# A change to a kernel

A Trainium2 kernel in raw Bass. Each change is traced through the code before it is run; then its result is given, and at the end why.

## The inputs

From the reference program:

~~~python
D_MODEL = 2048
BATCH = 1
SEQ = 512
DEPTH = 1
DEC_BATCH = 8
DEC_SEQ = 4
PAST_LEN = 2048
PAGE_SIZE = 128
N_HEADS = 8
N_KV_HEADS = 4
Q_PER_KV = N_HEADS // N_KV_HEADS
HEAD_DIM = 64
ROT_DIM = HEAD_DIM // 4
ROPE_THETA = 500000.0
Q_BLOCK = 128
ATT_WIDTH = N_HEADS * 2 * HEAD_DIM
KV_WIDTH = N_KV_HEADS * 2 * HEAD_DIM
LRU_WIDTH = 1024
LRU_BLOCKS = 8
LRU_BLOCK_W = LRU_WIDTH // LRU_BLOCKS
CONV_W = 4
LRU_C = 8.0
N_KEYS = 128
N_EXPERTS = N_KEYS * N_KEYS
PEER_HEADS = 8
PEER_TOPK = 16
PEER_KEY_DIM = 256
PEER_HALF = PEER_KEY_DIM // 2
PEER_POS_BLOCK = 128
RMS_EPS = 1e-6
OFF_Q = ATT_WIDTH
OFF_K = OFF_Q + KV_WIDTH
OFF_V = OFF_K + KV_WIDTH
OFF_L = OFF_V + LRU_WIDTH
OFF_GA = OFF_L + D_MODEL
IN_WIDTH = OFF_GA + D_MODEL
kernel_name = 'hybrid_diffattn_rglru_peer_step'
F32 = jnp.float32
~~~

The reference program's inputs, by name, type and shape:

~~~text
x_prompt: float32 [1, 512, 2048]
x_sample: float32 [8, 4, 2048]
cache_k: float32 [1, 160, 128, 4, 128]
cache_v: float32 [1, 160, 128, 4, 128]
state_conv: float32 [1, 8, 3, 1024]
state_h: float32 [1, 8, 1024]
page_table: int32 [8, 16]
norm1_g: float32 [1, 2048]
w_in: float32 [1, 2048, 7168]
lambda_q1: float32 [1, 64]
lambda_k1: float32 [1, 64]
lambda_q2: float32 [1, 64]
lambda_k2: float32 [1, 64]
subln_g: float32 [1, 128]
conv_w: float32 [1, 4, 1024]
conv_b: float32 [1, 1024]
lru_wa: float32 [1, 8, 128, 128]
lru_ba: float32 [1, 1024]
lru_wx: float32 [1, 8, 128, 128]
lru_bx: float32 [1, 1024]
lru_lambda: float32 [1, 1024]
w_att_up: float32 [1, 1024, 2048]
w_lru_up: float32 [1, 1024, 2048]
w_out: float32 [1, 2048, 2048]
norm2_g: float32 [1, 2048]
peer_wq: float32 [1, 2048, 2048]
peer_k1: float32 [1, 128, 128]
peer_k2: float32 [1, 128, 128]
peer_u: float32 [1, 16384, 2048]
peer_v: float32 [1, 16384, 2048]
final_g: float32 [2048]
~~~

## The kernel

This version passes the check below. Parts that the changes do not touch are left out, as marked.

~~~python
from contextlib import ExitStack, contextmanager
import numpy as np
import concourse.bass as bass
from concourse import mybir
F32 = mybir.dt.float32
I32 = mybir.dt.int32
U32 = mybir.dt.uint32
ALU = mybir.AluOpType
ACT = mybir.ActivationFunctionType
AX = mybir.AxisListType
P = 128
D = 2048
DC = D // P
SEQ, NB, NT = 512, 8, 4
TB = SEQ // P
NS = NB * NT
T = SEQ + NS
HALF = T // 2
NH, NG, HD = 8, 4, 64
AC = NH
LW, LB = 1024, 8
CW = 4
PAST, PAGE = 2048, 128
# ... lines 24 to 28 left out
HC = 256
COL_Q, COL_K, COL_V, COL_L, COL_GA, COL_GL = 0, 1024, 1536, 2048, 3072, 5120
NEG = -1e30
C_ID, C_CAUSAL, C_NEW, C_COMB, C_CS, C_ISC, C_REP, C_IOTA, C_ONE, C_PAGE, C_SEL, C_TOK = (
    0, 128, 256, 384, 448, 528, 530, 562, 578, 706, 707, 723)
C_END = 727
def shape_constants():
# ... lines 36 to 39 left out
    bb, g, comp, r, t = p // 64, p // 16 % 4, p // 8 % 2, p // 4 % 2, p % 4
# ... lines 41 to 60 left out
class Steps:
    def __init__(self, eng, sem):
        self.eng, self.sem, self.base, self.n = eng, sem, 0, 0
    def did(self, ins):
        ins.then_inc(self.sem, 1)
        self.n += 1
        return ins
    def settle(self):
        self.eng.wait_ge(self.sem, self.base + self.n)
# ... lines 70 to 77 left out
def build_trunk(nc, io):
    with ExitStack() as ctx:
# ... lines 80 to 83 left out
        PS = ctx.enter_context(nc.psum_tensor("PS", [P, 8, 512], F32))
        def at(off, words, spec=None, **dims):
            assert off + words <= AREA
            v = area[:, off:off + words]
            return v.rearrange(spec, **dims) if spec else v
        W_AT, X_AT, A_AT, L_AT, M_AT = 0, 16384, 25088, 29440, 33792
        R_AT = M_AT + 8704
        K_AT = AREA - 1500
        W = at(W_AT, 16384, "p (s k n) -> p s k n", s=4, k=DC)
        xnT = at(X_AT, DC * T, "p (k t) -> p k t", k=DC)
        attT = at(A_AT, AC * T, "p (h t) -> p h t", h=AC)
        lruT = at(L_AT, LB * T, "p (n t) -> p n t", n=LB)
        mT = at(M_AT, DC * T, "p (k t) -> p k t", k=DC)
        const = at(K_AT, C_END)
        ident, causal = const[:, C_ID:C_ID + P], const[:, C_CAUSAL:C_CAUSAL + P]
# ... lines 99 to 109 left out
        csel = small(1)
# ... lines 111 to 125 left out
        steps_v = Steps(nc.vector, sem("vector_steps"))
        steps_g = Steps(nc.gpsimd, sem("pool_steps"))
        held = {e.engine: sem(f"held_{n}") for n, e in enumerate((nc.vector, nc.scalar, nc.gpsimd, nc.tensor, nc.sync))}
        def settle_apart(steps):
            wait_apart(steps.eng, steps.sem, steps.base + steps.n)
        def wait_apart(eng, s, value):
            eng.wait_ge(s, value)
            eng.sem_inc(held[eng.engine], 1)
        out_done = sem("out_done")
        outs = [0]
        def store(eng, dst, src):
            eng.dma_start(dst, src).then_inc(out_done, 16)
# ... lines 138 to 148 left out
        def transposed_norm(k, src, dstT, gcol):
            nbank = 4 * 5
            def squares(act):
                if k == 0:
                    act.wait_ge(s_spl[3], 1)
                for tb in range(5):
# ... lines 155 to 158 left out
                    act.activation(junk[:rows(tb), tb % 2, :], src[:rows(tb), tb, :], ACT.Square,
                                   accum_out=ssq[:rows(tb), tb:tb + 1]).then_inc(s_sq, 1)
# ... lines 161 to 172 left out
            def scale(v):
                v.wait_ge(s_sq, 5 * (k + 1))
                v.tensor_scalar(rstd, ssq, 1.0 / D, EPS, ALU.mult, ALU.add).then_inc(s_ms, 1)
# ... lines 176 to 201 left out
            return squares, evac_scalar, scale, scale_block, evac_vector, turn
# ... lines 203 to 207 left out
        def load_gates(sp_, a, n):
            for m, name in enumerate(("lru_wa", "lru_wx")):
                sp_.dma_start(wab[:, a, m, :], io[name].rearrange("l n i j -> (l n) i j")[n]).then_inc(s_wab[a], 16)
        squares, evac_scalar, scale, scale_block, evac_vector, turn = transposed_norm(0, xs, xnT, 0)
        xp = io["x_prompt"][0].rearrange("(b p) d -> b p d", p=P)
        xsm = io["x_sample"].rearrange("b t d -> (b t) d")
        with nc.Block() as block:
            @block.sync
            def _(sp_):
                for tb in range(5):
                    sp_.dma_start(xs[:rows(tb), tb, :], xp[tb] if tb < TB else xsm).then_inc(s_x[tb], 16)
                    if tb == 0:
                        sp_.dma_start(const, io["const"]).then_inc(s_const, 16)
# ... lines 221 to 228 left out
            def _(act):
# ... lines 230 to 232 left out
                for r, name in enumerate(("conv_b", "lru_ba", "lru_bx", "lru_lambda")):
                    act.dma_start(prm[36 + r:37 + r, :], io[name]).then_inc(s_prm, 16)
                for r, name in enumerate(("lambda_q1", "lambda_k1", "lambda_q2", "lambda_k2")):
# ... lines 236 to 240 left out
                act.activation(lam2, stats[:, 0:2], ACT.Exp).then_inc(s_lame, 1)
                evac_scalar(act)
            @block.vector
            def _(v):
                v.memset(ssq, 1.0).then_inc(s_spl[3], 1)
                scale(v)
                v.wait_ge(s_lamq, 64)
                for a in range(2):
                    ins = v.tensor_tensor_reduce(lamp[:, a, :], lamq[:, 2 * a, :], lamq[:, 2 * a + 1, :], 1.0, 0.0,
                                                 ALU.mult, ALU.add, stats[:, a:a + 1])
# ... lines 251 to 261 left out
            def _(pe):
                pe.wait_ge(s_const, 16)
                pe.wait_ge(s_prm, 16 * 10)
                pe.transpose(PS[:, 7, 0:33], gains[0:33, :], ident[0:33, 0:33]).then_inc(s_gT, 1)
                for n in range(LB):
                    ins = pe.transpose(PS[:, 6, 40 * n:40 * n + 40], prm[0:40, n * P:(n + 1) * P], ident[0:40, 0:40])
# ... lines 268 to 271 left out
        vn = at(41472, 5 * 512, "p (b n) -> p b n", b=5)
        xlP = at(44032, LB * 515, "p (n t) -> p n t", n=LB)
        xlS = at(48152, LB * NB * 7, "p (n b j) -> p n b j", n=LB, b=NB)
# ... lines 275 to 281 left out
        hx = at(A_AT + 3248, NB)
# ... lines 283 to 287 left out
        def b_t(ap):
            return ap.rearrange("p (b t) -> p b t", b=NB)
        with nc.Block() as block:
            @block.sync
            def _(sp_):
# ... lines 293 to 298 left out
                with sp_.Fori(1, 4) as i:
                    for a in range(2):
# ... lines 301 to 303 left out
                        for m, name in enumerate(("lru_wa", "lru_wx")):
# ... lines 305 to 308 left out
            def _(pe):
# ... lines 310 to 324 left out
                with pe.Fori(0, 4) as i:
                    for a in range(2):
# ... lines 327 to 337 left out
                        for m in range(2):
                            pe.matmul(PS[:, 6 + m, :], wab[:, a, m, :], xc[:, a, 0:SEQ], start=True, stop=True)
                            ins = pe.matmul(PS[:, m, 0:NS], wab[:, a, m, :], xc[:, a, SEQ:T], start=True, stop=True)
                        ins.then_inc(s_gate, 1)
            @block.scalar
            def _(act):
                act.wait_ge(s_spl[0], 1)
                act.activation(sp[:, 1, :], sp[:, 0, :], ACT.Exp, scale=-1.0).then_inc(s_spl[1], 1)
                for n in range(LB):
# ... lines 347 to 349 left out
                    act.activation(xlP[:, n, 3 + HALF:515], PS[:, (2 * n + 1) % 4, 0:SEQ - HALF], ACT.Copy)
                    act.activation(xlS[:, n, :, 3:7], b_t(PS[:, (2 * n + 1) % 4, SEQ - HALF:HALF]),
                                   ACT.Copy).then_inc(s_xle, 1)
                def turn2(i, v_part):
                    for a in range(2):
                        for tb in range(5):
                            k = 5 * a + tb
                            wait_apart(act, s_qkv, i * 10 + k + 1)
                            if v_part:
                                dst = vn[:rows(tb), tb, HC * a:HC * (a + 1)]
                            else:
                                dst = qk[:rows(tb), tb, bass.ds(i * 512 + HC * a, HC)]
                            act.activation(dst, PS[:rows(tb), 4 + k % 2, 0:HC], ACT.Copy).then_inc(s_qkve, 1)
                        act.wait_ge(s_gate, i * 2 + a + 1)
                        for m, dst in ((0, rg), (1, ig)):
                            act.activation(dst[:, a, 0:SEQ], PS[:, 6 + m, :], ACT.Sigmoid, bias=pnb[:, a, 5 + m:6 + m])
                            ins = act.activation(dst[:, a, SEQ:T], PS[:, m, 0:NS], ACT.Sigmoid,
                                                 bias=pnb[:, a, 5 + m:6 + m])
                        ins.then_inc(s_sig, 1)
                        act.wait_ge(s_la, i * 2 + a + 1)
                        act.activation(av, rg[:, a, :], ACT.Exp)
                        act.activation(th, rg[:, a, :], ACT.Tanh, scale=-1.0).then_inc(s_ab, 1)
# ... lines 372 to 378 left out
            def _(v):
# ... lines 380 to 382 left out
                steps_v.did(v.tensor_scalar(neglam, neglam, -LAM_INIT, None, ALU.add))
                steps_v.settle()
                steps_v.did(v.scalar_tensor_tensor(csel, const[:, C_ISC + 1:C_ISC + 2], neglam,
                                                   const[:, C_ISC:C_ISC + 1], ALU.mult, ALU.add))
                v.wait_ge(s_pt, 16)
                steps_v.did(v.tensor_tensor(ptm.rearrange("p (b g) -> p b g", b=NB), pt.rearrange("p (b g) -> p b g", b=NB),
                                            const[:, C_SEL:C_SEL + 16].unsqueeze(1).broadcast_to([P, NB, 16]), ALU.mult))
                steps_v.settle()
                steps_v.did(v.tensor_reduce(ptf[:, 0, :], ptm.rearrange("p (b g) -> p b g", b=NB), AX.X, ALU.add))
                steps_v.settle()
                steps_v.did(v.tensor_scalar(ptf[:, 1, :], ptf[:, 0, :], 16.0, const[:, C_PAGE:C_PAGE + 1],
                                            ALU.mult, ALU.add))
                steps_v.settle()
                steps_v.did(v.tensor_scalar(ptf[:, 2, :], ptf[:, 1, :], 1.0, None, ALU.add))
                steps_v.settle()
                steps_v.did(v.tensor_copy(rowidx[:, 0:NB], ptf[:, 1, :]))
                steps_v.did(v.tensor_copy(rowidx[:, NB:2 * NB], ptf[:, 2, :]))
# ... lines 400 to 405 left out
                steps_v.did(v.tensor_scalar(sp[:, 2, :], sp[:, 1, :], 2.0, None, ALU.add))
                steps_v.settle()
                steps_v.did(v.reciprocal(sp[:, 2, :], sp[:, 2, :]))
# ... lines 409 to 413 left out
                steps_v.did(v.tensor_scalar(sp[:, 4, :], sp[:, 3, :], 1.0 / 17, 1.0 / 15, ALU.mult, ALU.add))
                for k in range(13, 0, -2):
# ... lines 416 to 418 left out
                    steps_v.did(v.tensor_scalar(sp[:, 4, :], sp[:, 4, :], 1.0 / k, None, ALU.add))
# ... lines 420 to 422 left out
                steps_v.did(v.tensor_tensor(sp[:, 6, :], sp[:, 5, :], sp[:, 7, :], ALU.add))
# ... lines 424 to 427 left out
                v.tensor_copy(xlS[:, :, :, 0:3], prmT[:, :, 0:24].rearrange("p n (b j) -> p n b j", b=NB)).then_inc(s_pad, 1)
                v.wait_ge(s_pad, 1)
                v.wait_ge(s_xle, 16)
                with steps_v.loop(4, 2 * 19) as i:
                    for a in range(2):
# ... lines 433 to 436 left out
                        xs_in = [xlP[:, bass.ds(n, 1), j:j + SEQ] for j in range(CW)]
                        xs_smp = [xlS[:, bass.ds(n, 1), :, j:j + NT].rearrange("p a b t -> p (a b) t") for j in range(CW)]
                        oP, oS = xc[:, a, 0:SEQ].unsqueeze(1), b_t(xc[:, a, SEQ:T])
                        steps_v.did(v.tensor_scalar(oP, xs_in[0], pnb[:, a, 0:1], pnb[:, a, 4:5], ALU.mult, ALU.add))
                        steps_v.did(v.tensor_scalar(oS, xs_smp[0], pnb[:, a, 0:1], pnb[:, a, 4:5], ALU.mult, ALU.add))
                        for j in range(1, CW):
                            steps_v.settle()
                            if j < CW - 1:
                                steps_v.did(v.scalar_tensor_tensor(oP, xs_in[j], pnb[:, a, j:j + 1], oP, ALU.mult, ALU.add))
                                steps_v.did(v.scalar_tensor_tensor(oS, xs_smp[j], pnb[:, a, j:j + 1], oS, ALU.mult, ALU.add))
                            else:
                                v.scalar_tensor_tensor(oP, xs_in[j], pnb[:, a, j:j + 1], oP, ALU.mult, ALU.add)
                                v.scalar_tensor_tensor(oS, xs_smp[j], pnb[:, a, j:j + 1], oS, ALU.mult,
                                                       ALU.add).then_inc(s_xc, 1)
# ... lines 451 to 456 left out
                        v.scalar_tensor_tensor(th, uu, 1.0, th, ALU.add, ALU.mult).then_inc(s_tm, 1)
# ... lines 458 to 460 left out
                        steps_v.did(v.tensor_tensor_scan(lruT[:, bass.ds(n, 1), 0:SEQ].rearrange("p a t -> p (a t)"),
                                                         av[:, 0:SEQ], uu[:, 0:SEQ], 0.0, ALU.mult, ALU.add))
                        hs = lruT[:, bass.ds(n, 1), SEQ:T].rearrange("p a (b t) -> p (a b) t", b=NB)
                        aS, uS = b_t(av[:, SEQ:T]), b_t(uu[:, SEQ:T])
                        prev = prmT[:, bass.ds(n, 1), 24:32].rearrange("p a b -> p (a b)").unsqueeze(2)
                        for t in range(NT):
                            steps_v.did(v.tensor_tensor(hx.unsqueeze(2), aS[:, :, t:t + 1], prev, ALU.mult))
                            steps_v.settle()
                            ins = v.tensor_tensor(hs[:, :, t:t + 1], hx.unsqueeze(2), uS[:, :, t:t + 1], ALU.add)
                            if t < NT - 1:
# ... lines 471 to 476 left out
        qT = at(0, NH * T, "p (h t) -> p h t", h=NH)
        kT = at(4352, NG * T, "p (g t) -> p g t", g=NG)
# ... lines 479 to 483 left out
        with nc.Block() as block:
            @block.vector
            def _(v):
                v.tensor_copy(last[:, :, 0:24].rearrange("p n (b j) -> p n b j", b=NB), xlS[:, :, :, 4:7])
                v.tensor_copy(last[:, :, 24:32], lruT[:, :, SEQ + NT - 1:T:NT])
                v.tensor_copy(last[:, :, 32:35], xlP[:, :, 512:515])
                v.tensor_copy(last[:, :, 35:36], lruT[:, :, SEQ - 1:SEQ]).then_inc(s_last, 1)
                for tb in range(5):
# ... lines 492 to 494 left out
                    cs = const[:np_, C_CS + 16 * tb:C_CS + 16 * tb + 8].unsqueeze(1).broadcast_to([np_, 24, 8])
                    sn = const[:np_, C_CS + 16 * tb + 8:C_CS + 16 * tb + 16].unsqueeze(1).broadcast_to([np_, 24, 8])
# ... lines 497 to 499 left out
                    for m, (x, y) in enumerate(((t1, cs), (t2, sn), (t2, cs), (t1, sn))):
# ... lines 501 to 503 left out
                    v.tensor_tensor(t2, tmp[:, 2], tmp[:, 3], ALU.add).then_inc(s_rope, 1)
# ... lines 505 to 507 left out
            def _(pe):
                pe.wait_ge(s_last, 1)
                for n in range(LB):
                    ins = pe.transpose(PS[0:36, 4 + n // 4, (n % 4) * P:(n % 4 + 1) * P], last[:, n, :], ident)
                ins.then_inc(s_lastT, 1)
                for tb in range(5):
                    pe.wait_ge(s_rope, tb + 1)
                    for q in range(3):
# ... lines 516 to 518 left out
                        for j in range(4):
                            ins = pe.transpose(PS[:, n % 4, j * P:j * P + rows(tb)],
                                               qk[:rows(tb), tb, (4 * q + j) * P:(4 * q + j + 1) * P], ident[:rows(tb), :rows(tb)])
                        ins.then_inc(s_qkt, 1)
            @block.scalar
            def _(act):
                for tb in range(5):
                    for q in range(3):
                        n = 3 * tb + q
                        dst = qT[:, 4 * q:4 * q + 4, tb * P:tb * P + rows(tb)] if q < 2 else kT[:, :, tb * P:tb * P + rows(tb)]
                        act.wait_ge(s_qkt, n + 1)
                        act.activation(dst, PS[:, n % 4, :].rearrange("p (j t) -> p j t", j=4)[:, :, 0:rows(tb)],
                                       ACT.Copy).then_inc(s_qke, 1)
            @block.sync
            def _(sp_):
# ... lines 534 to 537 left out
                for tb in range(5):
                    store(sp_, vp[tb] if tb < TB else vs, vn[:rows(tb), tb, :])
                for tb in range(5):
                    sp_.wait_ge(s_rope, tb + 1)
                    store(sp_, kp[tb] if tb < TB else ks, qk[:rows(tb), tb, 1024:1536])
                sp_.wait_ge(s_lrow, 1)
                store(sp_, io["conv_sample"][0].rearrange("b j c -> (b j) c"), lastrows[0:24, :])
                store(sp_, io["h_sample"][0], lastrows[24:32, :])
                store(sp_, io["conv_prompt"][0, 0], lastrows[32:35, :])
                store(sp_, io["h_prompt"][0], lastrows[35:36, :])
                sp_.wait_ge(out_done, 16 * outs[0])
        pb = at(8064, 2 * 2 * SEQ, "p (b c k) -> p b c k", b=2, c=2)
        wTb = at(10112, 2 * SEQ, "p (b k) -> p b k", b=2)
        dg = at(11136, 2 * 2 * P, "p (b c k) -> p b c k", b=2, c=2)
        st = at(11648, 3 * 8, "p (b c) -> p b c", b=3)
        qbd = at(39008, NB * NG * 64, "p (b g c) -> p b g c", b=NB, g=NG)
        kTn = at(44032, NG * NS, "p (g t) -> p g t", g=NG)
        s_qbd = sem("q_blockdiag")
        s_S, s_nb, s_p, s_dg = sem("scores"), sem("neg_max"), sem("exp"), sem("diagonals")
        s_wt, s_wte, s_pv, s_att = sem("weights_T"), sem("weights_T_sbuf"), sem("values"), sem("att_sbuf")
        s_mk = sem("masked")
        its = [(h, qb) for h in range(NH) for qb in range(TB)]
        SC = HD ** -0.5
        cache = [io[n].rearrange("l n (r k) g c -> (l n r) (k g c)", k=8) for n in ("cache_k", "cache_v")]
# ... lines 562 to 570 stand in the diff
        with nc.Block() as block:
            @block.gpsimd
            def _(g_):
                steps_g.did(g_.memset(qbd, 0.0))
                for c in range(2):
                    for g in range(NG):
                        for r in range(2):
                            col = 16 * g + 8 * c + 4 * r
                            steps_g.settle()
                            steps_g.did(g_.tensor_copy(qbd[64 * c:64 * c + 64, :, g, col:col + 4],
                                           qT[64 * c:64 * c + 64, 2 * g + r, SEQ:T].rearrange("p (b t) -> p b t", b=NB)))
# ... lines 582 to 588 stand in the diff
                    h, qb = its[it]
                    if it >= 3:
                        pe.wait_ge(s_p, it - 2)
                    for c in range(2):
                        ins = pe.matmul(PS[:, c + 2 * (it % 3), 0:(qb + 1) * P], qT[64 * c:64 * c + 64, h, qb * P:(qb + 1) * P],
                                        kT[64 * c:64 * c + 64, h // 2, 0:(qb + 1) * P], start=True, stop=True)
                    ins.then_inc(s_S, 1)
                def weights(it):
                    h, qb = its[it]
                    pe.wait_ge(s_dg, it + 1)
                    if it >= 1:
                        pe.wait_ge(s_wte, it)
                    for kb in range(qb + 1):
                        for c in range(2):
                            ins = pe.matmul(PS[:, 6, kb * P:(kb + 1) * P], pb[:, it % 2, c, kb * P:(kb + 1) * P],
                                            dg[:, it % 2, c, :], start=c == 0, stop=c == 1)
                    ins.then_inc(s_wt, 1)
                def values(it):
                    h, qb = its[it]
                    pe.wait_ge(s_wte, it + 1)
                    if it >= 1:
                        pe.wait_ge(s_att, it)
                    for kb in range(qb + 1):
                        ins = pe.matmul(PS[:, 7, 0:P], vn[:, kb, (h // 2) * P:(h // 2 + 1) * P],
                                        wTb[:, it % 2, kb * P:(kb + 1) * P], start=kb == 0, stop=kb == qb)
                    ins.then_inc(s_pv, 1)
                scores(0)
                scores(1)
                for it in range(len(its) + 1):
# ... lines 618 to 621 left out
                    if it >= 1:
                        values(it - 1)
            @block.vector
            def _(v):
                def front(it):
# ... lines 627 to 630 left out
                    steps_v.did(v.tensor_tensor(dgl, dgl, causal.unsqueeze(1).broadcast_to([P, 2, P]), ALU.add))
                    steps_v.settle()
                    steps_v.did(v.tensor_reduce(st[:, it % 3, 0:2], PS[:, b0:b0 + 2, 0:(qb + 1) * P], AX.X, ALU.max))
                    steps_v.settle()
                    v.tensor_scalar(st[:, it % 3, 2:4], st[:, it % 3, 0:2], -SC, None, ALU.mult).then_inc(s_nb, 1)
                def back(it):
# ... lines 637 to 639 left out
                    steps_v.did(v.reciprocal(st[:, it % 3, 6:8], st[:, it % 3, 4:6]))
# ... lines 641 to 643 left out
                    for c in range(2):
                        ins = v.tensor_scalar(dg[:, it % 2, c, :], ident, st[:, it % 3, 6 + c:7 + c], None, ALU.mult)
                    ins.then_inc(s_dg, 1)
                def take(it):
                    h, qb = its[it]
                    v.wait_ge(s_pv, it + 1)
                    v.tensor_copy(attT[:, h, qb * P:(qb + 1) * P], PS[:, 7, 0:P]).then_inc(s_att, 1)
# ... lines 651 to 660 left out
            def _(act):
                def exps(it):
                    h, qb = its[it]
                    act.wait_ge(s_nb, it + 1)
                    if it >= 2:
                        act.wait_ge(s_wt, it - 1)
                    for c in range(2):
                        ins = act.activation(pb[:, it % 2, c, 0:(qb + 1) * P], PS[:, c + 2 * (it % 3), 0:(qb + 1) * P],
                                             ACT.Exp, bias=st[:, it % 3, 2 + c:3 + c], scale=SC,
                                             accum_out=st[:, it % 3, 4 + c:5 + c])
                    ins.then_inc(s_p, 1)
                def take_weights(it):
                    h, qb = its[it]
                    act.wait_ge(s_wt, it + 1)
                    if it >= 2:
                        act.wait_ge(s_pv, it - 1)
                    act.activation(wTb[:, it % 2, 0:(qb + 1) * P], PS[:, 6, 0:(qb + 1) * P],
                                   ACT.Copy).then_inc(s_wte, 1)
                exps(0)
                for it in range(len(its)):
                    if it + 1 < len(its):
                        exps(it + 1)
# ... lines 683 to 691 stand in the diff
        s_new, s_nbs, s_ps, s_c64 = sem("new_scores"), sem("sample_neg_max"), sem("sample_exp"), sem("sample_diag")
# ... lines 693 to 833 stand in the diff
        w_q = io["peer_wq"][0].rearrange("(k p) n -> p k n", p=P)
        def load_up(sp_, cols):
            sp_.dma_start(W[:, 2, 0:AC, :], w_att_up[:, :, cols]).then_inc(w_in_sem[2], 16)
            sp_.dma_start(W[:, 2, AC:DC, :], w_lru_up[:, :, cols]).then_inc(w_in_sem[2], 16)
        def stage7_first_loads(sp_):
            load_w(sp_, 0, w_in[:, :, COL_GA:COL_GA + HC])
            load_w(sp_, 1, w_in[:, :, COL_GL:COL_GL + HC])
            load_up(sp_, slice(0, HC))
        SQW = AC * T // 2
        asq = at(33792, AC * T)
        ars = at(38144, AC * T)
        af = at(A_AT, AC * T)
        g08 = at(44300, 1)
        s_asq, s_ams, s_art, s_aps = sem("att_squares"), sem("att_mean_squares"), sem("att_root"), sem("att_sums")
        s_attn = sem("att_normed")
        sga = at(44400, 4 * HALF, "p (x t) -> p x t", x=4)
        sgl = at(45500, 4 * HALF, "p (x t) -> p x t", x=4)
# ... lines 851 to 854 left out
        with nc.Block() as block:
# ... lines 856 to 870 left out
            def _(pe):
# ... lines 872 to 879 left out
                with pe.Fori(0, NCH) as i:
# ... lines 881 to 890 left out
                    for x in range(4):
                        for part, src, free in ((0, attT, s_sga), (1, lruT, s_sgl)):
# ... lines 893 to 899 left out
            def _(act):
                for r in range(2):
                    sl = slice(SQW * r, SQW * (r + 1))
                    act.wait_ge(s_ams, r + 1)
                    act.activation(ars[:, sl], ars[:, sl], ACT.Sqrt).then_inc(s_art, 1)
                with act.Fori(0, NCH) as i:
                    for part, dst, tile_done, s, merged in ((0, sga, s_ga, s_sga, s_mA), (1, sgl, s_gl, s_sgl, s_mB)):
                        for x in range(4):
                            act.wait_ge(tile_done, i * 4 + x + 1)
                            act.wait_ge(merged, i * 4 + x + 1)
                            act.activation(dst[:, x, :], PS[:, 4 * part + x, 0:HALF], ACT.Sigmoid).then_inc(s, 1)
            @block.vector
            def _(v):
                v.sem_inc(s_mA, 4)
                v.sem_inc(s_mB, 4)
                for r in range(2):
                    sl = slice(SQW * r, SQW * (r + 1))
                    v.tensor_tensor(asq[:, sl], af[:, sl], af[:, sl], ALU.mult).then_inc(s_asq, 1)
                steps_v.did(v.tensor_scalar(g08, gT[:, 32:33], 1.0 - LAM_INIT, None, ALU.mult))
                for r in range(2):
                    v.wait_ge(s_aps, 8 * (r + 1))
                    v.tensor_scalar(ars[:, SQW * r:SQW * (r + 1)].rearrange("p (k t) -> p k t", k=8), PS[:, :, 0:HALF],
                                    1.0 / P, EPS, ALU.mult, ALU.add).then_inc(s_ams, 1)
                for r in range(2):
                    sl = slice(SQW * r, SQW * (r + 1))
                    v.wait_ge(s_art, r + 1)
                    steps_v.did(v.reciprocal(ars[:, sl], ars[:, sl]))
                    steps_v.settle()
                    v.scalar_tensor_tensor(af[:, sl], af[:, sl], g08, ars[:, sl], ALU.mult, ALU.mult).then_inc(s_attn, 1)
                with steps_v.loop(NCH, 4) as i:
                    for x in range(4):
                        dst = mT[:, bass.ds(i * 2 + x // 2, 1), (x % 2) * HALF:(x % 2 + 1) * HALF].rearrange("p a t -> p (a t)")
                        v.wait_ge(s_up, i * 4 + x + 1)
                        v.tensor_tensor(dst, sga[:, x, :], PS[:, x, 0:HALF], ALU.mult).then_inc(s_mA, 1)
                        steps_v.did(v.tensor_tensor(sgl[:, x, :], sgl[:, x, :], PS[:, 4 + x, 0:HALF], ALU.mult))
                        steps_v.settle()
                        v.tensor_tensor(dst, dst, sgl[:, x, :], ALU.add).then_inc(s_mB, 1)
# ... lines 937 to 944 left out
        with nc.Block() as block:
            @block.sync
            def _(sp_):
                for tb in range(5):
                    sp_.dma_start(h[:rows(tb), tb, :], xp[tb] if tb < TB else xsm).then_inc(s_xr, 16)
# ... lines 950 to 965 left out
            def _(v):
                v.sem_inc(s_hadd, 5)
                v.wait_ge(s_xr, 16 * 5)
                with v.Fori(0, NCH // 2) as i:
                    for a in range(2):
                        for tb in range(5):
                            v.wait_ge(s_o, i * 10 + 5 * a + tb + 1)
                            dst = h[:rows(tb), tb, bass.ds(i * (2 * HC) + HC * a, HC)]
                            v.tensor_tensor(dst, dst, PS[:rows(tb), tb, 0:HC], ALU.add).then_inc(s_hadd, 1)
# ... lines 975 to 979 left out
        squares, evac_scalar, scale, scale_block, evac_vector, turn = transposed_norm(1, h, xn2T, 16)
        with nc.Block() as block:
# ... lines 982 to 992 left out
            def _(v):
                scale(v)
# ... lines 995 to 1002 left out
            def _(pe):
                pe.wait_ge(s_kk, 32)
                for a in range(2):
                    ins = pe.transpose(PS[:, 4, a * NK:(a + 1) * NK], kk[:, a, :], ident)
# ... lines 1007 to 1036 left out
        def key_scores(tb, u=slice(0, 2)):
            return PS[:, 4 + tb // 2, (tb % 2) * 2 * NK:(tb % 2 + 1) * 2 * NK].rearrange("p (u n) -> p u n", u=2)[:, u]
        with nc.Block() as block:
# ... lines 1040 to 1062 left out
            def _(act):
                act.sem_inc(s_qpe, 4)
                with act.Fori(0, NCH // 2) as i:
                    for a in range(2):
# ... lines 1067 to 1071 left out
                        act.activation(gexp, rel, ACT.Exp).then_inc(s_gexp, 1)
            @block.vector
            def _(v):
# ... lines 1075 to 1081 left out
                with steps_v.loop(PH, per) as head:
# ... lines 1083 to 1097 left out
                    did(v.tensor_tensor(cand[:, :, 0:P].rearrange("p b (i j) -> p b i j", i=8),
                                        vals[:, :, 0, 0:8].unsqueeze(3).broadcast_to([P, 5, 8, 16]),
                                        vals[:, :, 1, :].unsqueeze(2).broadcast_to([P, 5, 8, 16]), ALU.add))
                    did(v.tensor_tensor(cand[:, :, P:SUMS], vals[:, :, 0, 8:16],
                                        vals[:, :, 1, 0:1].broadcast_to([P, 5, 8]), ALU.add))
# ... lines 1103 to 1127 left out
                    did(v.tensor_tensor(selpf[:, 0, :], selpf[:, 0, :], pick[:, 0, :], ALU.add))
                    did(v.tensor_tensor(selpf[:, 1, :], selpf[:, 1, :], pick[:, 0, :], ALU.subtract))
                    for u in range(2):
                        settle()
                        did(v.tensor_tensor(eq, selpf[:, u, :].unsqueeze(2).broadcast_to([P, 80, 16]),
                                            const[:, C_IOTA:C_IOTA + 16].unsqueeze(1).broadcast_to([P, 80, 16]), ALU.is_equal))
# ... lines 1134 to 1138 left out
                        did(v.tensor_reduce(pick[:, u, :], picked, AX.X, ALU.add))
                    settle()
                    pk = pick.rearrange("p u (b k) -> p u b k", b=5)
                    did(v.scalar_tensor_tensor(eid[:, 0:SEQ].rearrange("p (b m) -> p b m", b=TB)[:, :, bass.ds(head * 16, 16)],
                                               pk[:, 0, 0:TB], float(NK), pk[:, 1, 0:TB], ALU.mult, ALU.add))
                    did(v.scalar_tensor_tensor(eidS[0:NS, bass.ds(head * 16, 16)], pk[0:NS, 0, TB], float(NK),
                                               pk[0:NS, 1, TB], ALU.mult, ALU.add))
                    v.wait_ge(s_gexp, head + 1)
                    did(v.tensor_reduce(gsum, gexp, AX.X, ALU.add))
                    settle()
                    did(v.reciprocal(gsum, gsum))
                    settle()
                    did(v.tensor_tensor(gate[:, 0:SEQ].rearrange("p (b m) -> p b m", b=TB)[:, :, bass.ds(head * 16, 16)],
                                        gexp[:, 0:TB], gsum[:, 0:TB].unsqueeze(2).broadcast_to([P, TB, 16]), ALU.mult))
                    did(v.tensor_tensor(gateS[0:NS, bass.ds(head * 16, 16)], gexp[0:NS, TB],
                                        gsum[0:NS, TB:TB + 1].broadcast_to([NS, 16]), ALU.mult))
                    settle()
                for g in range(4):
                    for src, dst in ((eidS, eid), (gateS, gate)):
                        did(v.tensor_copy(dst[NS * g:NS * (g + 1), SEQ:T], src[0:NS, NS * g:NS * (g + 1)]))
                lo, hi, left, right = slice(0, HF), slice(HF, P), slice(P, P + HF), slice(P + HF, 2 * P)
# ... lines 1160 to 1177 left out
        SEG = [slice(0, P), slice(P, P + HF), slice(P + HF, 2 * P), slice(2 * P, 3 * P), slice(3 * P, SEQ), slice(SEQ, T)]
# ... lines 1179 to 1210 left out
        with nc.Block() as block:
# ... lines 1212 to 1238 left out
            def _(g_):
                g_.sem_inc(s_used, RING)
                def gather(table, turn_no, first):
                    for q in range(RING // 4):
                        wait_apart(g_, s_used, turn_no * RING + (4 * q + 4))
                        g_.tensor_copy(stage[:, 4 * q:4 * q + 4], eid[:, bass.ds(first + 4 * q, 4)]).then_inc(s_staged, 1)
                        wait_apart(g_, s_staged, turn_no * 2 + (q + 1))
# ... lines 1246 to 1249 left out
                def gather_products(j):
                    wait_apart(g_, s_elc, j + 1)
                    g_.tensor_copy(stage_e, eidx[:, bass.ds(j * PR, PR)]).then_inc(s_es, 1)
                    wait_apart(g_, s_es, j + 1)
# ... lines 1254 to 1261 left out
                g_.sem_inc(s_elc, 1)
                g_.wait_ge(s_eidx, 1)
                g_.wait_ge(s_all, 1)
# ... lines 1265 to 1270 left out
            def _(v):
# ... lines 1272 to 1286 left out
                def coefs(k):
                    cols = SEG[k]
# ... lines 1289 to 1304 left out
                def weigh(dst, first, trips, products_too):
                    with v.Fori(first, first + trips) as i:
                        for s in range(RING):
                            v.wait_ge(s_in[s], i * 16 + (16 * V0 + 16))
                            v.wait_ge(s_used, i * RING + (RING * V0 + s + RING))
                            v.scalar_tensor_tensor(dst, ring[s], acts[:, bass.ds(i * RING + s, 1)], dst, ALU.mult,
                                                   ALU.add).then_inc(s_used, 1)
# ... lines 1312 to 1362 left out
            def _(act):
# ... lines 1364 to 1378 left out
                def gelu(k):
                    cols = SEG[k]
                    act.wait_ge(s_act, k + 1)
                    act.activation(acts[:, cols], acts[:, cols], ACT.Gelu).then_inc(s_gelu, 1)
                def root(b):
# ... lines 1384 to 1392 left out
                    act.activation(junk2[0:np_], src, ACT.Square, accum_out=fsq[0:np_, b:b + 1]).then_inc(s_coef, 1)
                    act.wait_ge(s_coef, b + 1)
                    act.activation(frs[0:np_, b:b + 1], fsq[0:np_, b:b + 1], ACT.Sqrt, bias=eps[0:np_],
                                   scale=1.0 / D).then_inc(s_root2, 1)
# ... lines 1397 to 1425 left out
            def _(pe):
# ... lines 1427 to 1454 left out
                pe.wait_ge(s_vd, TB + 1)
# ... lines 1456 to 1480 left out
~~~

## The check

Each version is built for the chip and then run in the instruction-level simulator with its race detector on. The run must end, and the outputs must be finite and agree with the reference within bounds. A version can fail by a data race, a semaphore race, a deadlock, NaN or inf, wrong values, a read of memory that it has not written, or a refusal by the build. The simulator fills memory that was never written with NaN and refuses most reads of bytes that still belong to an earlier tile.

## Change 1, to the kernel above

~~~diff
--- before.py
+++ after.py
@@ -562,9 +562,14 @@
         slots = at(W_AT, 16384, "p (s m) -> p s m", s=4)
         kv = at(W_AT, 16384, "p (s j n) -> p s j n", s=4, j=8)
         s_cache = [sem(f"cache_slot{s}_in") for s in range(4)]
-        def slot_of(bb, hf):
-            return 3 - 2 * bb - hf
-        def load_cache(g_, what, b, hf, slot):
+        halves = [item for b in range(NB + 1) for item in
+                  [(0, b, hf) for hf in range(2) if b < NB] + [(1, b - 1, hf) for hf in range(2) if b]]
+        def slot_of(what, b, hf):
+            return 3 - halves.index((what, b, hf)) % 4
+        def wait_cache(eng, what, b, hf):
+            eng.wait_ge(s_cache[slot_of(what, b, hf)], 16 * (halves.index((what, b, hf)) // 4 + 1))
+        def load_cache(g_, what, b, hf):
+            slot = slot_of(what, b, hf)
             g_.indirect_dma_start(slots[:, slot, :], None, cache[what],
                                   bass.IndirectOffsetOnAxis(ap=rowidx[:, hf * NB + b:hf * NB + b + 1], axis=0)
                                   ).then_inc(s_cache[slot], 16)
@@ -582,7 +587,7 @@
                 steps_g.settle()
                 g_.tensor_copy(kTn, kT[:, :, SEQ:T]).then_inc(s_qbd, 1)
                 g_.wait_ge(s_qbd, 1)
-                load_cache(g_, 0, 0, 0, slot_of(0, 0))
+                load_cache(g_, 0, 0, 0)
             @block.tensor
             def _(pe):
                 def scores(it):
@@ -683,9 +688,9 @@
                     take_weights(it)
         KTs = at(33792, 4 * 512, "p (s k) -> p s k", s=4)
         pS = at(35840, PAST + NS)
-        wTs = at(37920, 17 * 64, "p (j c) -> p j c", j=17)
+        wTs = at(37920, 17 * NS, "p (j c) -> p j c", j=17)
         snew = at(44160, NS)
-        comb = at(44192, 64)
+        comb = at(44192, NS)
         sst = at(44256, 16)
         vo = at(44300, 512)
         s_T, s_evA, s_evB, s_sc = sem("k_transposed"), sem("kT_scalar"), sem("kT_vector"), sem("sample_scores")
@@ -693,141 +698,156 @@
         s_w, s_wA, s_wB, s_v, s_pve = (sem("sample_weights_T"), sem("weights_T_scalar"), sem("weights_T_vector"),
                                       sem("sample_values"), sem("sample_att_sbuf"))
         s_vo, s_vt = sem("sample_values_sbuf"), sem("sample_values_T")
-        PAIRS = NB // 2
+        def half_rows(b):
+            return slice(64 * (b % 2), 64 * (b % 2) + 64)
         with nc.Block() as block:
             @block.gpsimd
             def _(g_):
-                for pr in range(PAIRS):
-                    for what in range(2):
-                        for bb in range(2):
-                            for hf in range(2):
-                                b, slot = 2 * pr + bb, slot_of(bb, hf)
-                                if (pr, what, bb, hf) == (0, 0, 0, 0):
-                                    continue
-                                if what == 0 and pr >= 1:
-                                    g_.wait_ge(s_v, 4 * (pr - 1) + 2 * bb + hf + 1)
-                                if what == 1:
-                                    g_.wait_ge(s_T, 16 * b + 8 * (hf + 1))
-                                load_cache(g_, what, b, hf, slot)
+                for q, (what, b, hf) in enumerate(halves):
+                    if q == 0:
+                        continue
+                    if q >= 4:
+                        what_, b_, hf_ = halves[q - 4]
+                        if what_ == 0:
+                            g_.wait_ge(s_T, 16 * b_ + 8 * (hf_ + 1))
+                        else:
+                            g_.wait_ge(s_v, 2 * b_ + hf_ + 1)
+                    load_cache(g_, what, b, hf)
             @block.tensor
             def _(pe):
-                def turn_keys(pr, n):
-                    bb, u = n // 16, n % 16
+                def turn_keys(b, u):
                     qd, g = u // 4, u % 4
-                    U = 32 * pr + n
-                    slot = slot_of(bb, u // 8)
+                    U = 16 * b + u
                     if u % 8 == 0:
-                        pe.wait_ge(s_cache[slot], 16 * (2 * pr + 1))
-                    if n < 3 and pr:
-                        pe.wait_ge(s_wA, pr)
-                        pe.wait_ge(s_wB, 2 * pr)
-                    elif U >= 3:
-                        pe.wait_ge((s_evA, s_evB)[(U - 3) % 2], (U - 3) // 2 + 1)
+                        wait_cache(pe, 0, b, u // 8)
+                    if U >= 2:
+                        pe.wait_ge((s_evA, s_evB)[U % 2], (U - 2) // 2 + 1)
                     for j in range(4):
-                        ins = pe.transpose(PS[:, 5 + U % 3, j * P:(j + 1) * P],
-                                           kv[:, slot, (qd % 2) * 4 + j, g * P:(g + 1) * P], ident)
+                        ins = pe.transpose(PS[:, 5 + U % 2, j * P:(j + 1) * P],
+                                           kv[:, slot_of(0, b, u // 8), (qd % 2) * 4 + j, g * P:(g + 1) * P], ident)
                     ins.then_inc(s_T, 1)
-                def score(pr, n):
-                    bb, u = n // 16, n % 16
+                def score(b, u):
                     qd, g = u // 4, u % 4
-                    U = 32 * pr + n
+                    U = 16 * b + u
                     pe.wait_ge((s_evA, s_evB)[U % 2], U // 2 + 1)
-                    if n == 0 and pr:
-                        pe.wait_ge(s_ps, pr)
-                    pe.matmul(PS[64 * bb:64 * bb + 64, qd, :], qbd[:, 2 * pr + bb, g, :], KTs[:, U % 4, :],
+                    if u == 0 and b >= 2:
+                        pe.wait_ge(s_ps, b - 1)
+                    pe.matmul(PS[half_rows(b), qd, :], qbd[:, b, g, :], KTs[:, U % 4, :],
                               start=g == 0, stop=g == 3).then_inc(s_sc, 1)
-                for pr in range(PAIRS):
-                    for n in range(34):
-                        if n < 32:
-                            turn_keys(pr, n)
-                        if n >= 2:
-                            score(pr, n - 2)
-                    if pr:
-                        pe.wait_ge(s_pve, pr)
-                    for bb in range(2):
-                        for g in range(NG):
-                            ins = pe.matmul(PS[64 * bb:64 * bb + 64, 4, 0:NS], qbd[:, 2 * pr + bb, g, :], kTn[:, g, :],
-                                            start=g == 0, stop=g == 3)
+                def new_scores(b):
+                    if b >= 2:
+                        pe.wait_ge(s_pve, b - 1)
+                    for g in range(NG):
+                        ins = pe.matmul(PS[half_rows(b), 4, 0:NS], qbd[:, b, g, :], kTn[:, g, :],
+                                        start=g == 0, stop=g == 3)
                     ins.then_inc(s_new, 1)
-                    pe.wait_ge(s_c64, pr + 1)
-                    pe.wait_ge(s_evA, 16 * (pr + 1))
-                    pe.wait_ge(s_evB, 16 * (pr + 1))
+                def values(b):
+                    R, o = half_rows(b), 64 * (b % 2)
+                    pe.wait_ge(s_c64, b + 1)
                     for j in range(16):
-                        ins = pe.matmul(PS[:, 5 + j // 8, (j % 8) * 64:(j % 8 + 1) * 64], pS[:, j * P:(j + 1) * P], comb,
+                        ins = pe.matmul(PS[:, 7, j * NS:(j + 1) * NS], pS[R, j * P:(j + 1) * P], comb[R],
                                         start=True, stop=True)
-                        if j % 8 == 7:
-                            ins.then_inc(s_w, 1)
-                    pe.matmul(PS[0:NS, 7, 0:64], pS[:, PAST:PAST + NS], comb, start=True, stop=True).then_inc(s_w, 1)
-                    pe.wait_ge(s_wA, pr + 1)
-                    pe.wait_ge(s_wB, 2 * (pr + 1))
-                    for bb in range(2):
-                        dst = PS[32 * bb:32 * bb + 32, 4, :]
-                        cols = slice(32 * bb, 32 * bb + 32)
-                        for hf in range(2):
-                            pe.wait_ge(s_cache[slot_of(bb, hf)], 16 * (2 * pr + 2))
-                            if hf == 0:
-                                pe.matmul(dst, wTs[0:NS, 16, cols], vn[0:NS, TB, :], start=True, stop=False)
-                            for j in range(8):
-                                ins = pe.matmul(dst, wTs[:, 8 * hf + j, cols],
-                                                kv[:, slot_of(bb, hf), j, :], start=False, stop=hf == 1 and j == 7)
-                            ins.then_inc(s_v, 1)
-                    pe.wait_ge(s_vo, pr + 1)
+                    ins.then_inc(s_w, 1)
+                    pe.matmul(PS[0:NS, 5, 0:NS], pS[R, PAST:PAST + NS], comb[R], start=True, stop=True).then_inc(s_w, 1)
+                    pe.wait_ge(s_wA, b + 1)
+                    pe.wait_ge(s_wB, b + 1)
+                    if b:
+                        pe.wait_ge(s_pve, b)
+                    dst = PS[o:o + NS, 4, :]
+                    pe.matmul(dst, wTs[0:NS, 16, :], vn[0:NS, TB, :], start=True, stop=False)
+                    for hf in range(2):
+                        wait_cache(pe, 1, b, hf)
+                        for j in range(8):
+                            ins = pe.matmul(dst, wTs[:, 8 * hf + j, :], kv[:, slot_of(1, b, hf), j, :],
+                                            start=False, stop=hf == 1 and j == 7)
+                        ins.then_inc(s_v, 1)
+                    pe.wait_ge(s_vo, b + 1)
                     for g in range(NG):
-                        for bb in range(2):
-                            o = 32 * bb + 8 * g
-                            ins = pe.matmul(PS[:, 4, o:o + 8], vo[0:64, g * P:(g + 1) * P], ident[0:64, o:o + 8],
-                                            start=True, stop=True)
+                        ins = pe.matmul(PS[:, 4, 64 + 8 * g:72 + 8 * g], vo[o:o + NS, g * P:(g + 1) * P],
+                                        ident[o:o + NS, o + 8 * g:o + 8 * g + 8], start=True, stop=True)
                     ins.then_inc(s_vt, 1)
-            def take_keys(eng, copy, pr, parity, s):
-                for n in range(parity, 32, 2):
-                    U = 32 * pr + n
+                for b in range(NB + 1):
+                    if b < NB:
+                        for n in range(18):
+                            if n < 16:
+                                turn_keys(b, n)
+                            if n >= 2:
+                                score(b, n - 2)
+                        new_scores(b)
+                    if b:
+                        values(b - 1)
+            def take_keys(eng, copy, b, parity, s):
+                for n in range(parity, 16, 2):
+                    U = 16 * b + n
                     eng.wait_ge(s_T, U + 1)
                     if U >= 4:
                         eng.wait_ge(s_sc, U - 3)
-                    copy(KTs[:, U % 4, :], PS[:, 5 + U % 3, :]).then_inc(s, 1)
+                    copy(KTs[:, U % 4, :], PS[:, 5 + U % 2, :]).then_inc(s, 1)
             @block.scalar
             def _(act):
                 def copy(dst, src):
                     return act.activation(dst, src, ACT.Copy)
-                for pr in range(PAIRS):
-                    take_keys(act, copy, pr, 0, s_evA)
-                    act.wait_ge(s_nbs, pr + 1)
-                    act.activation(pS[:, 0:PAST].rearrange("p (a k) -> p a k", a=4), PS[:, 0:4, :], ACT.Exp, bias=sst[:, 3:4],
-                                   scale=SC, accum_out=sst[:, 4:5])
-                    act.activation(pS[:, PAST:PAST + NS], snew, ACT.Exp, bias=sst[:, 3:4], scale=SC,
-                                   accum_out=sst[:, 5:6]).then_inc(s_ps, 1)
-                    act.wait_ge(s_w, 3 * pr + 1)
-                    copy(wTs[:, 0:8, :].rearrange("p j c -> p (j c)"), PS[:, 5, :]).then_inc(s_wA, 1)
+                def take_weights(b):
+                    act.wait_ge(s_w, 2 * b + 1)
+                    if b:
+                        act.wait_ge(s_v, 2 * b)
+                    copy(wTs[:, 0:16, :].rearrange("p j c -> p (j c)"), PS[:, 7, :]).then_inc(s_wA, 1)
+                def exps(b):
+                    R = half_rows(b)
+                    act.wait_ge(s_nbs, b + 1)
+                    act.activation(pS[R, 0:PAST].rearrange("p (a k) -> p a k", a=4), PS[R, 0:4, :], ACT.Exp,
+                                   bias=sst[R, 3:4], scale=SC, accum_out=sst[R, 4:5])
+                    act.activation(pS[R, PAST:PAST + NS], snew[R], ACT.Exp, bias=sst[R, 3:4], scale=SC,
+                                   accum_out=sst[R, 5:6]).then_inc(s_ps, 1)
+                for b in range(NB + 1):
+                    if b < NB:
+                        take_keys(act, copy, b, 0, s_evA)
+                    if b:
+                        take_weights(b - 1)
+                    if b < NB:
+                        exps(b)
             @block.vector
             def _(v):
-                for pr in range(PAIRS):
-                    take_keys(v, v.tensor_copy, pr, 1, s_evB)
-                    v.wait_ge(s_new, pr + 1)
-                    steps_v.did(v.tensor_tensor(snew, PS[:, 4, 0:NS], const[:, C_NEW + NS * pr:C_NEW + NS * (pr + 1)], ALU.add))
-                    steps_v.did(v.tensor_reduce(sst[:, 0:1], PS[:, 0:4, :], AX.XY, ALU.max))
-                    steps_v.settle()
-                    steps_v.did(v.tensor_reduce(sst[:, 1:2], snew, AX.X, ALU.max))
-                    steps_v.settle()
-                    steps_v.did(v.tensor_tensor(sst[:, 2:3], sst[:, 0:1], sst[:, 1:2], ALU.max))
-                    steps_v.settle()
-                    v.tensor_scalar(sst[:, 3:4], sst[:, 2:3], -SC, None, ALU.mult).then_inc(s_nbs, 1)
-                    v.wait_ge(s_ps, pr + 1)
-                    steps_v.did(v.tensor_tensor(sst[:, 6:7], sst[:, 4:5], sst[:, 5:6], ALU.add))
-                    steps_v.settle()
-                    steps_v.did(v.reciprocal(sst[:, 7:8], sst[:, 6:7]))
-                    steps_v.settle()
-                    v.tensor_scalar(comb, const[:, C_COMB:C_COMB + 64], sst[:, 7:8], csel, ALU.mult,
-                                    ALU.mult).then_inc(s_c64, 1)
-                    v.wait_ge(s_w, 3 * pr + 2)
-                    v.tensor_copy(wTs[:, 8:16, :].rearrange("p j c -> p (j c)"), PS[:, 6, :]).then_inc(s_wB, 1)
-                    v.wait_ge(s_w, 3 * pr + 3)
-                    v.tensor_copy(wTs[0:NS, 16, :], PS[0:NS, 7, 0:64]).then_inc(s_wB, 1)
-                    v.wait_ge(s_v, 4 * (pr + 1))
-                    v.tensor_copy(vo[0:64], PS[0:64, 4, :]).then_inc(s_vo, 1)
-                    v.wait_ge(s_vt, pr + 1)
-                    cols = slice(SEQ + 2 * NT * pr, SEQ + 2 * NT * (pr + 1))
-                    v.tensor_copy(attT[:, :, cols].rearrange("p h (b t) -> p h b t", b=2),
-                                  PS[:, 4, 0:64].rearrange("p (b h t) -> p h b t", b=2, h=NH)).then_inc(s_pve, 1)
+                def take_new_weights(b):
+                    v.wait_ge(s_w, 2 * b + 2)
+                    if b:
+                        v.wait_ge(s_v, 2 * b)
+                    v.tensor_copy(wTs[0:NS, 16, :], PS[0:NS, 5, 0:NS]).then_inc(s_wB, 1)
+                def softmax(b):
+                    R, bb = half_rows(b), b % 2
+                    v.wait_ge(s_new, b + 1)
+                    new = C_NEW + NS * (b // 2)
+                    steps_v.did(v.tensor_tensor(snew[R], PS[R, 4, 0:NS], const[R, new:new + NS], ALU.add))
+                    steps_v.did(v.tensor_reduce(sst[R, 0:1], PS[R, 0:4, :], AX.XY, ALU.max))
+                    steps_v.settle()
+                    steps_v.did(v.tensor_reduce(sst[R, 1:2], snew[R], AX.X, ALU.max))
+                    steps_v.settle()
+                    steps_v.did(v.tensor_tensor(sst[R, 2:3], sst[R, 0:1], sst[R, 1:2], ALU.max))
+                    steps_v.settle()
+                    v.tensor_scalar(sst[R, 3:4], sst[R, 2:3], -SC, None, ALU.mult).then_inc(s_nbs, 1)
+                    v.wait_ge(s_ps, b + 1)
+                    steps_v.did(v.tensor_tensor(sst[R, 6:7], sst[R, 4:5], sst[R, 5:6], ALU.add))
+                    steps_v.settle()
+                    steps_v.did(v.reciprocal(sst[R, 7:8], sst[R, 6:7]))
+                    steps_v.settle()
+                    v.tensor_scalar(comb[R], const[R, C_COMB + NS * bb:C_COMB + NS * (bb + 1)], sst[R, 7:8], csel[R],
+                                    ALU.mult, ALU.mult).then_inc(s_c64, 1)
+                def take_values(b):
+                    o = 64 * (b % 2)
+                    v.wait_ge(s_v, 2 * (b + 1))
+                    v.tensor_copy(vo[o:o + NS], PS[o:o + NS, 4, :]).then_inc(s_vo, 1)
+                    v.wait_ge(s_vt, b + 1)
+                    v.tensor_copy(attT[:, :, SEQ + NT * b:SEQ + NT * (b + 1)],
+                                  PS[:, 4, 64:64 + NS].rearrange("p (h t) -> p h t", h=NH)).then_inc(s_pve, 1)
+                for b in range(NB + 1):
+                    if b < NB:
+                        take_keys(v, v.tensor_copy, b, 1, s_evB)
+                    if b:
+                        take_new_weights(b - 1)
+                    if b < NB:
+                        softmax(b)
+                    if b:
+                        take_values(b - 1)
         w_att_up = io["w_att_up"][0].rearrange("(k p) n -> p k n", p=P)
         w_lru_up = io["w_lru_up"][0].rearrange("(k p) n -> p k n", p=P)
         w_out = io["w_out"][0].rearrange("(k p) n -> p k n", p=P)
~~~

### Trace

1. The diff, in order.
 - `halves`, `slot_of`, `wait_cache`, `load_cache`: cache halves are numbered 0..31 and go to slot `3 - index % 4`; semaphores `s_cache[slot]`.
 - The preceding block's `load_cache(g_, 0, 0, 0)`.
 - `wTs` shrinks to 17*32 words and `comb` to 32.
 - Pool loop: waits on `s_T` and `s_v`.
 - TensorE: keys in banks 5 and 6, scores in 0–3, new scores, values and transposed values in 4, weights in 7, new weights in 5.
 - ScalarE and VectorE: work per sequence on `half_rows(b)`; `take_weights`, `softmax`, `take_values`.

2. The load order. `halves` is (0,0,0),(0,0,1) at 0,1; (0,1,*),(1,0,*) at 2–5; (0,2,*),(1,1,*) at 6–9; ...; (0,7,*),(1,6,*) at 26–29; (1,7,*) at 30,31. Slots go 3,2,1,0 cyclically. Index 0 uses slot 3, words 12288–16383, and `st` ends at 11672, so the early load misses the attention buffers printed.

3. Can a load overwrite a half still being read? Load 4 (slot 3) waits `s_T` >= 8, and transposes u=0..7 of b=0 read that half. Load 8 waits on index 4: `s_v` >= 1, the first value half of b=0. Load 30 waits on index 26: `s_T` >= 16*7+8 = 120. Each increment sits on the last reading matmul, and the Trainium skill's TensorE page says matmuls complete in program order. TensorE waits 16 for index 0, 32 for index 4, 16*8 for 30. A slot's next load is issued only after the previous half was waited for and consumed, so no two loads mix in one count.

4. Key pipeline. `turn_keys` writes bank `5 + U % 2` after the evacuation of U-2: U=2 waits `s_evA` >= 1, U=127 waits `s_evB` >= 63. Even U goes to ScalarE and odd to VectorE, one bank each. `KTs[:, U % 4]` is rewritten after `s_sc` >= U-3, that is, after score U-4. At b=1, n=0 (U=16) the wait is `s_evA` >= 8, the count left by b=0. These counts agree.

5. Banks 0–3. `score(b, 0)` for b>=2 waits `s_ps` >= b-1, the exps of b-2, which used the same 64 rows. VectorE's max over those rows precedes `s_nbs`, which precedes the exps. Scores of b+1 go to the other 64 partitions while VectorE or ScalarE read b. Is that a bank conflict? The Trainium skill's PSUM page puts collisions and the cleared zero region per bank and 32-partition quadrant; rows 0–63 and 64–127 share no quadrant, so this is allowed. Accumulation at a bank runs g=0..3 with `start=g == 0`, confined to its half.

6. Bank 4 carries three uses. `new_scores(1)` writes rows 64–127, columns 0–31, while VectorE may read rows 0–63: other quadrants. `values(0)` writes rows 0–31 across 512 columns, after `s_c64` >= 1, hence after `softmax(0)` read those rows. The last use, `PS[:, 4, 64 + 8 * g:...]`, writes all 128 partitions. Could it meet VectorE reading `PS[R, 4, 0:NS]` in `softmax(1)`? It waits `s_vo` >= 1, which comes from `take_values(0)`, placed after `softmax(1)` on VectorE; softmax has settled by then. `new_scores(2)` waits `s_pve` >= 1, so that copy has ended too. That closes b=0; for b=7 no next softmax exists.

7. Bank 7 takes 16*32 = 512 columns from `values(b)`. Its predecessor was read by `take_weights(b-1)`, and `values(b-1)` waited `s_wA` >= b. Bank 5 is shared by even keys and the new weights: is the last even key evacuated first? `score(b+1, 14)` waited `s_evA`, and comes earlier on TensorE. The following key transpose into bank 5 comes after `s_wB` >= b+1, so VectorE's read is done. The shared bank holds up.

8. Deadlock, iteration b=1. TensorE: keys 1, `new_scores(1)`, `values(0)`. VectorE: keys 1, `take_new_weights(0)`, `softmax(1)`, `take_values(0)`. ScalarE: keys 1, `take_weights(0)`, `exps(1)`. `values(0)` needs `s_c64` >= 1, supplied in VectorE's iteration 0. It posts `s_w` 1 and 2 needing only keys 1 from VectorE's and ScalarE's iteration 1; both weight copies then run. `softmax(1)` needs `s_new` 2, already issued, and `s_ps` 2, which ScalarE gives after `take_weights(0)`. Value matmuls need loads 4 and 5, gated only by b=0 transposes. Then `s_vo`, transposes, `s_pve`. At b=2, load 8 needs `s_v` >= 1, already posted, and the `s_v` >= 2 wait in `take_weights(1)` is met by `values(0)`. At b=8 only `values(7)` remains, and its `s_w` 15 and 16 match `2 * 7 + 1` and `2 * 7 + 2`. No cycle.

9. Reuse of SBUF. `pS`, `snew`, `sst`, `comb` and `vo` alternate halves. `exps(2)` overwrites `pS` rows of b=0 after `take_weights(1)` saw `s_w` >= 3, past both uses by `values(0)`. VectorE rewrites `comb[R]` for b=2 after `take_values(0)` waited `s_v` >= 2. `snew[R]` is rewritten after `s_ps`. `wTs` is overwritten only after `s_v` >= 2b. Written halves precede reads everywhere: no read of `vo` outside its 32 rows.

10. Space: `pS` ends at 37920; `wTs` ends at 38464, below `qbd` at 39008. `comb` ends at 44224, below `sst` at 44256.

11. Values and legality. `comb[R]` takes 32 columns at `C_COMB + NS*bb`; the old kernel split the same 64 columns by `bb`, since sequence bb's rows were 32*bb+8g. The mask `C_NEW + NS*(b//2)` equals the old `pr`. Score column chunk 4*qd+j comes from slot half qd//2, block (qd%2)*4+j, matching `wTs[:, 8 * hf + j]`. In the transposed values, `vo` and `ident` both start at partition o (0 or 64), and ident's columns o+8g select row 8g+n. This lands as (h t), as `attT` expects. `pS[R]` and `comb[R]` start together, and so do VectorE's operands; outputs start at quadrant borders. The lines building `C_COMB` are left out, but its old use fixes the layout.

12. The riskiest access is the full-height write in bank 4 while the next sequence's new scores live there; `pe.wait_ge(s_vo, b + 1)` closes it. Residual risk lies in a conflict check stricter than quadrants for banks 0–4. The forecast is a pass.

Verdict before the run: it passes the check (chance of passing: 84 in 100).

### Result

The version passed the check.

## Why change 1 passed

A near version failed with a data race:

~~~text
PsumBankConflict: PSUM bank conflict (core 0): PE WRITE(PS) and the earlier DVE READ(PS) both use PSUM bank 4, partitions 0-31, and nothing orders them: the earlier instruction is DVE instruction #722 and engine PE is only synchronized with DVE instructions through #721.
Prior Instruction I-5089 : DVE TensorCopy wait:S[sample_values_T]>=7 out=[dt.float32@area_set+25624:[[53100, 128], [544, 8], [1, 4]]] in=[dt.float32@PS_set+2112:[[4096, 128], [1, 32]]]  update:S[sample_att_sbuf]++1
[cut]
~~~

From that version to this one:

~~~diff
--- before.py
+++ after.py
@@ -736,4 +736,6 @@
                               start=g == 0, stop=g == 3).then_inc(s_sc, 1)
                 def new_scores(b):
+                    if b >= 2:
+                        pe.wait_ge(s_pve, b - 1)
                     for g in range(NG):
                         ins = pe.matmul(PS[half_rows(b), 4, 0:NS], qbd[:, b, g, :], kTn[:, g, :],
@@ -747,5 +749,5 @@
                                         start=True, stop=True)
                     ins.then_inc(s_w, 1)
-                    pe.matmul(PS[0:NS, 4, P:P + NS], pS[R, PAST:PAST + NS], comb[R], start=True, stop=True).then_inc(s_w, 1)
+                    pe.matmul(PS[0:NS, 5, 0:NS], pS[R, PAST:PAST + NS], comb[R], start=True, stop=True).then_inc(s_w, 1)
                     pe.wait_ge(s_wA, b + 1)
                     pe.wait_ge(s_wB, b + 1)
@@ -811,5 +813,5 @@
                     if b:
                         v.wait_ge(s_v, 2 * b)
-                    v.tensor_copy(wTs[0:NS, 16, :], PS[0:NS, 4, P:P + NS]).then_inc(s_wB, 1)
+                    v.tensor_copy(wTs[0:NS, 16, :], PS[0:NS, 5, 0:NS]).then_inc(s_wB, 1)
                 def softmax(b):
                     R, bb = half_rows(b), b % 2
~~~

Bank 4 is the fragile place: new scores, value sums and transposed values all use it, and VectorE runs `softmax(b)` before `take_values(b-1)`. So `s_c64` >= b+1 says nothing about the copy that ends `take_values(b-1)`.

The near version's message shows this at the last trip. The copy waits `S[sample_values_T]>=7`, so b is 6, and reads offset 2112 = 4*512 + 64, `PS[:, 4, 64:64 + NS]`. The writer is not printed. By the code it is the first bank-4 write of `values(7)`, `PS[0:NS, 4, P:P + NS]`, issued after only `s_c64` >= 8; the next bank-4 write there stands behind `s_wB` >= 8, which VectorE posts after that copy. At earlier trips the next sequence's key waits on `s_evB`, which VectorE posts later than that copy, supply the order; after b=7 no keys follow.

In the passing version these weights go to bank 5. The first bank-4 write of `values(b)` is the `dst` matmul, behind `pe.wait_ge(s_pve, b)`; at b=7 that covers `take_values(6)`. The added `s_pve` wait in `new_scores` repeats an order those key waits already give; a run with it alone is not run.

The message's rule is that two engines' accesses to one bank and the same partitions need an order whatever the columns. The Trainium skill's PSUM page says the same per bank and quadrant.

On a chip. No chip run of this version is shown, and a pass in the simulator leaves that open.

The trace in hindsight. The forecast was right. Step 6 came nearest: its `s_vo` argument correctly keeps the full-height transposes off `softmax(b+1)`. It never tested the start of `values(b)` against `take_values(b-1)`, and so left out `if b: pe.wait_ge(s_pve, b)`. The move to bank 5 closes the hazard the near version ran into; that wait, which the repair does not touch, repeats an order that `s_wB` >= b+1 gives already, since VectorE runs `take_values(b-1)` before `take_new_weights(b)`.

Steps 5 and 6 allow for two overlaps that cannot occur. `score(b+1, 0)` waits for an `s_evA` that ScalarE posts after `exps(b)`, so scores of b+1 are not written while b is read. `new_scores(1)` follows scores that waited for an `s_evB` posted after `softmax(0)`. The overlap across quadrants that nothing orders is the `dst` matmuls of `values(b)` beside the bank-4 read in `softmax(b+1)`.

Step 7 is false for the last trip: "`score(b+1, 14)` waited `s_evA`" names `score(8, 14)`, which does not exist; at b=7 `score(7, 14)` does it. Its `s_wB` argument for reuse of bank 5 is right.

Step 11 took the layout of `C_COMB` from its old use, since the lines that build it are left out. The pass settles that layout for the test, and step 12's doubt: the checker accepted separate quadrants of one bank.

To carry over. When a software pipeline lets one PSUM bank serve consecutive items, test the first write of the last item against the previous item's final read, since waits that come with the next item's loads or keys are absent there.
